# A change to a kernel

A Trainium2 kernel in Tile. Each change is traced through the code before it is run; then its result is given, and at the end why.

## The inputs

From the reference program:

~~~python
D_MODEL = 1024
BATCH = 1
SEQ = 1024
DEPTH = 2
DEC_BATCH = 8
DEC_SEQ = 4
PAST_LEN = 8192
PAGE_SIZE = 128
N_MIXERS = 2
N_A = (DEPTH + 1) // 2
N_B = DEPTH // 2
W_LRU = 1536
N_BLK = 16
BLK_W = W_LRU // N_BLK
CONV_W = 4
LRU_C = 8.0
EXPAND = 128
H_B = D_MODEL // EXPAND
DK_B = EXPAND
DV_B = D_MODEL // H_B
INNER_B = H_B * DK_B
CHUNK = 64
EPS = 1e-6
kernel_name = "hawk_hgrn2_hybrid_step"
_drawn_inputs = setup_inputs
def setup_inputs(seed: int = 0) -> dict:
    key = jax.random.key(seed)
    ks = jax.random.split(key, 24)
    nrm = jax.random.normal
    f32 = jnp.float32
    a_sig = jax.random.uniform(ks[12], (N_A, W_LRU), f32, 0.9, 0.999)
    return {
        "x_prompt": nrm(ks[0], (BATCH, SEQ, D_MODEL), f32),
        "x_sample": nrm(ks[1], (DEC_BATCH, DEC_SEQ, D_MODEL), f32),
        "state_lru_h": 0.5 * nrm(ks[2], (N_A, DEC_BATCH, W_LRU), f32),
        "state_lru_conv": nrm(ks[3], (N_A, DEC_BATCH, CONV_W - 1, W_LRU), f32),
        "state_hgrn": 0.5 * nrm(ks[4], (N_B, DEC_BATCH, H_B, DK_B, DV_B), f32),
        "norm_gain": 1.0 + 0.1 * nrm(ks[5], (DEPTH, D_MODEL), f32),
        "a_w_in": nrm(ks[6], (N_A, D_MODEL, 2 * W_LRU), f32) * D_MODEL ** -0.5,
        "a_conv_w": nrm(ks[7], (N_A, CONV_W, W_LRU), f32) * CONV_W ** -0.5,
        "a_conv_b": 0.01 * nrm(ks[8], (N_A, W_LRU), f32),
        "a_w_r": nrm(ks[9], (N_A, N_BLK, BLK_W, BLK_W), f32) * BLK_W ** -0.5,
        "a_b_r": 0.01 * nrm(ks[10], (N_A, W_LRU), f32),
        "a_w_i": nrm(ks[11], (N_A, N_BLK, BLK_W, BLK_W), f32) * BLK_W ** -0.5,
        "a_b_i": 0.01 * nrm(ks[13], (N_A, W_LRU), f32),
        "a_lambda": jnp.log(a_sig) - jnp.log1p(-a_sig),
        "a_w_out": nrm(ks[14], (N_A, W_LRU, D_MODEL), f32) * W_LRU ** -0.5,
        "b_w_in": nrm(ks[15], (N_B, D_MODEL, 4 * INNER_B), f32) * D_MODEL ** -0.5,
        "b_lb_logits": nrm(ks[16], (DEPTH, INNER_B), f32),
        "b_o_gain": 1.0 + 0.1 * nrm(ks[17], (N_B, INNER_B), f32),
        "b_w_out": nrm(ks[18], (N_B, INNER_B, D_MODEL), f32) * INNER_B ** -0.5,
        "final_gain": 1.0 + 0.1 * nrm(ks[19], (D_MODEL,), f32),
    }
def setup_inputs(seed=0):
    import zlib
    import numpy as np
    out = dict(_drawn_inputs(seed))
    spreads = {}
    factors = {'a_b_r': 24.584, 'a_b_i': 8.0}
    for name, (base, spread) in spreads.items():
        noise = np.random.default_rng([zlib.crc32(name.encode()), seed]).standard_normal(out[name].shape)
        drawn = base * np.exp(spread * noise) if base else spread * noise
        out[name] = __import__('jax').numpy.asarray(drawn.astype(out[name].dtype))
    for name, factor in factors.items():
        out[name] = (out[name] * factor).astype(out[name].dtype)
    return out
~~~

## The kernel

This version passes the check below. Parts that the changes do not touch are left out, as marked.

~~~python
from contextlib import ExitStack
from itertools import chain, cycle, islice
from random import Random
import numpy as np
import concourse.bacc as bacc
import concourse.bass as bass
import concourse.tile as tile
from concourse import mybir
from concourse._compat import with_exitstack
from concourse.bass_utils import run_bass_kernel_spmd
from concourse.masks import make_identity
F32 = mybir.dt.float32
F32R = mybir.dt.float32r
U8 = mybir.dt.uint8
I32 = mybir.dt.int32
AF = mybir.ActivationFunctionType
ALU = mybir.AluOpType
PSUM = bass.MemoryType.PSUM
KB = 5
# ... lines 20 to 30 stand in the diff
D = 1024
SEQ = 1024
NB = 8
NS = 4
TOK = SEQ + NB * NS
CH = 352
NCH = 3
WL = 1536
KD = D // 128
ML = WL // 128
H = 8
EPS = 1e-6
HT, QT = TOK // 2, TOK // 4
Y2 = 10
class Flow:
# ... lines 46 to 52 left out
        self.ops = []
        self.writer = {}
        self.readers = {}
        self.main = None
    def add(self, eng, us, emit, r=(), w=(), prio=5, kb=0, main=False, both=False):
        i = len(self.ops)
        deps = set()
        for k in r:
            if k in self.writer:
                deps.add(self.writer[k])
        for k in w:
            if k in self.writer:
                deps.add(self.writer[k])
            deps.update(self.readers.get(k, ()))
        if main:
            if self.main is not None:
                deps.add(self.main)
            self.main = i
        for k in w:
            self.writer[k] = i
            self.readers[k] = []
        for k in r:
            self.readers.setdefault(k, []).append(i)
        deps.discard(i)
        self.ops.append((eng, us, emit, deps, prio, kb, self.side if eng == "PE" and not main else 0.0, both))
# ... lines 78 to 82 left out
    def plan(self, key, stop=None):
# ... lines 84 to 88 left out
        dma = 0.0
        for i in range(n):
            if not left[i]:
                wait[self.ops[i][0]].append(i)
        starts, ends, took, order = [0.0] * n, [0.0] * n, [0.0] * n, []
        for _ in range(n):
# ... lines 95 to 99 left out
            _, us, _, _, _, kb, _, both = self.ops[i]
# ... lines 101 to 104 left out
            if kb:
                dma = max(dma, t0 + 2.6) + kb / 250.0
# ... lines 107 to 111 left out
            for j in self.after[i]:
                ready[j] = max(ready[j], end + self.lag(i, j))
                left[j] -= 1
                if not left[j]:
                    wait[self.ops[j][0]].append(j)
        last = max(t for t, o in zip(ends, self.ops) if self.until in (None, o[0]))
        return last, starts, ends, order, took
    def back(self, key, took):
# ... lines 120 to 124 left out
        for i in range(n):
            if not left[i]:
                wait[self.ops[i][0]].append(i)
        starts = [0.0] * n
        for _ in range(n):
# ... lines 130 to 137 left out
            for j in deps:
                ready[j] = max(ready[j], t0 + us + self.lag(j, i))
                left[j] -= 1
                if not left[j]:
                    wait[self.ops[j][0]].append(j)
        return starts
    def search(self, best, tries, first):
        rng = Random(1)
        key, late = list(best[1]), [i for i in best[3] if self.ops[i][0] == "PE" and best[1][i] > first + 20.0][0]
        end = best[2][late]
        for _ in range(tries):
            t = rng.uniform(0.0, first)
            near = [i for i, k in enumerate(key) if abs(k - t) < 2.0]
            new = list(key)
# ... lines 152 to 158 left out
        return min(best, self.plan(key), key=lambda g: g[0])
    def run(self, tries=0, first=0.0):
        self.after = [[] for _ in self.ops]
# ... lines 162 to 165 left out
        for _ in range(self.TURNS):
# ... lines 167 to 182 left out
def tile_trunk(ctx: ExitStack, tc: tile.TileContext, xT, prm, hc, w0, wg, wo0, w1, wo1, s_in,
               yT, h_out, c_out, sp_out, ss_out):
    nc = tc.nc
    V, S, G, T, Q = nc.vector, nc.scalar, nc.gpsimd, nc.tensor, nc.sync
    const = ctx.enter_context(tc.tile_pool(name="const", bufs=1))
    wts = ctx.enter_context(tc.tile_pool(name="wts", bufs=2, reuse_waits="tile"))
    chunks = ctx.enter_context(tc.tile_pool(name="chunks", bufs=6, reuse_waits="tile"))
    acts = ctx.enter_context(tc.tile_pool(name="acts", bufs=16))
    work = ctx.enter_context(tc.tile_pool(name="work", bufs=1, reuse_waits="tile"))
    psum = ctx.enter_context(tc.tile_pool(name="psum", bufs=1, space=PSUM))
    def C(name, dt=F32):
        return work.tile([128, TOK], dt, tag="C", bufs=9, name=name)
    R = work.tile([128, 4, TOK], F32, tag="R", name="R")
    P = const.tile([128, NPRM], F32, name="prm_sb")
# ... lines 197 to 199 left out
    def pv(name):
        return P[:, PRM[name][0]:PRM[name][1]]
    def chunk(c):
        return slice(c * CH, (c + 1) * CH)
    def mm3(out, w, xh, xl, first, last, chained=False):
        wh, wl = w
        T.matmul(out, wh, xh, start=first, stop=False, skip_group_check=chained)
        T.matmul(out, wh, xl, start=False, stop=False, skip_group_check=chained)
        T.matmul(out, wl, xh, start=False, stop=last, skip_group_check=chained)
    def run(*gens):
        for g in gens:
            for _ in g:
                pass
    ident = const.tile([128, 128], F32, name="ident")
    make_identity(nc, ident)
    ones = const.tile([128, 128], F32, name="ones")
# ... lines 216 to 222 stand in the diff
        smn[0] += n
        return a
    x1a = [nc.dram_tensor(f"x1a_{m}", (128, TOK), F32, kind="Internal").ap() for m in range(KD)]
    x1d = [nc.dram_tensor(f"x1_{m}", (128, TOK), F32, kind="Internal").ap() for m in range(KD)]
    xn = nc.dram_tensor("xn", (KD, 128, TOK), F32, kind="Internal").ap()
    KR = chunks.tile([128, KB * CH], F32, tag="k", bufs=1, name="k")
    def spans(n):
        return [(a, min(128, n - a)) for a in range(0, n, 128)]
    def norm_sum(sums, acc, n, start, stop):
        for s, (a, u) in zip(sums, spans(n)):
            T.matmul(s[:u], acc[:, a:a + u], ones[:, :1], start=start, stop=stop)
    def new_acts():
        hs, ls = [], []
        for k in range(KD):
# ... lines 237 to 241 left out
    MASK = {}
    for key in (0, 1, 2, 4, 8):
        MASK[key] = const.tile([128, 32], U8, name=f"mask{key}")
    sel = const.tile([128, 32], F32, name="sel")
    bm = const.tile([96, NB], F32, name="bm")
    xh, xl = new_acts()
    with ExitStack() as l0:
        pl = l0.enter_context(tc.tile_pool(name="l0", bufs=1, reuse_waits="tile"))
        fl = Flow("PE")
        def fixed(name, shape, dt=F32, pool=None):
            return (pool or pl).tile(shape, dt, tag=name, name=name)
        def ring(name, n, cols=CH, dt=F32):
            return cycle([(pl.tile([128, cols], dt, tag=f"{name}{i}", name=f"{name}_{i}"), (name, i)) for i in range(n)])
        def banks(tag, n):
            return cycle([(psum.tile([128, 512], F32, tag=tag, bufs=n, name=tag), (tag, i)) for i in range(n)])
        def dma(dst, src, r=(), w=(), prio=5, kb=180, q=Q):
            fl.add("SP" if q is Q else "ACT", 0.45, lambda: q.dma_start(dst, src), r, w, prio, kb * (1.0 if r else 0.75))
        def low(n, dst, src, r, w, prio=5):
            act(n, lambda: S.activation(dst, src, AF.Copy, scale=-1.0), r, w, prio)
            fl.add("POOL", 0.93, lambda: G.dma_start(dst.bitcast(F32), src, accum_op=ALU.add), (*r, *w), w, prio, n / 2)
        def act(n, emit, r, w, prio=5, more=0.0):
            fl.add("ACT", 0.25 + 0.0007 * n + more, emit, r, w, prio)
        def dve(n, emit, r, w, prio=5, both=False):
            fl.add("DVE", 0.13 + 0.0011 * n, emit, r, w, prio, both=both)
        def pool(n, emit, r, w, prio=5):
            fl.add("POOL", 0.1 + 0.00245 * n, emit, r, w, prio)
        def subtract(e, n, b, x, a, r, w, prio):
            emit = lambda: e.tensor_tensor(b, x, a.bitcast(F32), op=ALU.subtract)
            if e is G:
                pool(n, emit, r, w, prio)
            else:
                dve(n, emit, r, w, prio, True)
# ... lines 274 to 281 left out
        raws, his, los = (
            cycle([(wts.tile([128, 512], dt, tag=tag, bufs=n, name="w" + tag), (tag, i)) for i in range(n)])
# ... lines 284 to 286 left out
        ks = [(KR[:, chunk(i)], ("k", i)) for i in range(KB)]
# ... lines 288 to 290 left out
        cs = hct[:, ML * NB:].rearrange("p (m b j) -> p m b j", m=ML, b=NB)
# ... lines 292 to 296 left out
        ST = C("ST")
# ... lines 298 to 307 left out
        def weights(src, n, prio=2, e=G, at=None, q=Q, own=()):
            own = iter(own)
            got = []
            for a in range(0, n, 512):
                m = min(512, n - a)
                raw, *rk = next(own, None) or next(raws)
                if at:
                    (hi, hk), (lo, lk) = ((o[:, a:a + m], k) for o, k in at)
                else:
                    (hi, hk), (lo, lk) = next(his), next(los)
                dma(raw[:, :m], src[:, a:a + m], (), rk, prio, m / 2, q)
                act(m, lambda hi=hi, raw=raw, m=m: S.copy(hi[:, :m], raw[:, :m]), rk, (hk,), prio)
                subtract(e, m, lo[:, :m], raw[:, :m], hi[:, :m], (*rk, hk), (lk,), prio)
                got.append((hi, lo, hk, lk))
            def get(k):
                q = slice((k % 4) * 128, (k % 4 + 1) * 128)
                hi, lo, hk, lk = got[k // 4]
                return hi[:, q], lo[:, q], (hk, lk)
            return get
        def product(w, xs, step=8, more=()):
            ps, pk = next(mm)
            n = len(xs)
            for s in range(0, n, step):
                ks = range(s, min(n, s + step))
                def emit(ks=ks):
                    for k in ks:
                        mm3(ps[:, :CH], w(k)[:2], *xs[k][:2], k == 0, k == n - 1)
                fl.add("PE", 0.48 * len(ks), emit, (*(q for k in ks for q in (*xs[k][2], *w(k)[2])), *more), (pk,), 1, main=True)
            return ps, pk
# ... lines 337 to 350 left out
        def squares(k, x, xk, acc, eng=None, own=None, mult=False):
# ... lines 352 to 360 left out
        def norm(acc, own=None):
# ... lines 362 to 371 left out
            fl.add("POOL", 1.2, lambda: G.tensor_tensor(r[:, :3], r[:, :3], mhalf[:, :3], op=ALU.pow), (rk,), (rk,), 0)
# ... lines 373 to 379 left out
        def scaled_parts(c, k, x, xk, bc, bk, g, gk, e, prio=1):
# ... lines 381 to 552 left out
        def out_last(src):
# ... lines 554 to 588 left out
            own = [next(xos) for _ in range(NXO)]
# ... lines 590 to 605 left out
        def first1(i, c):
# ... lines 607 to 610 left out
            if i == 0:
                o, ok = pairs[1][:, 0, q], [("R", 1, 0, c)]
# ... lines 613 to 621 left out
        warm, wk = next(hg)
        for _ in range(WARM):
# ... lines 624 to 630 left out
        def smalls():
            def v(f, *a, **k):
                seq((("sm",),), 0.5, ("DVE", lambda: f(*a, **k)))
# ... lines 634 to 636 left out
            hbr, hbi, nl, t1, e, z, z2, po = (small(12) for _ in range(8))
# ... lines 638 to 651 left out
            v(V.tensor_scalar, nl, nl, 0.0, None, op0=ALU.max)
            cp, cn = small(12), small(12)
            v(V.scalar_tensor_tensor, cp, po, 2.0, nl, op0=ALU.mult, op1=ALU.add)
            v(V.tensor_scalar, cn, cp, -4.0, None, op0=ALU.mult)
            v(V.tensor_scalar, cp, cp, 2.0, None, op0=ALU.mult)
            hbd = small(8)
            for i, hb in ((0, hbr), (1, hbi)):
                for j in range(3):
                    w = slice(32 * j, 32 * j + 32)
                    v(V.tensor_copy, hbd[w, 4 * i:4 * i + 4], hb[w].rearrange("p (g j) -> p g j", j=3)[:, :, j])
        def smalls1():
            def v(f, *a, **k):
# ... lines 664 to 671 stand in the diff
            seq((("sm1",),), 6, ("ACT", lambda: S.activation(e0, e0, AF.Exp)))
            seq((("sm1",),), 6, ("ACT", lambda: S.activation(e1, e1, AF.Exp)))
            ttv(mx, e0, e1, ALU.add)
            v(V.reciprocal, mx, mx)
            ttv(e0, e0, mx, ALU.mult)
            ttv(e1, e1, mx, ALU.mult)
            ttv(e1, e0, e1, ALU.add)
            ttv(lb, e1, e0, ALU.subtract)
            v(V.tensor_scalar, lc, lb, -0.5, 0.5, op0=ALU.mult, op1=ALU.add)
# ... lines 681 to 686 stand in the diff
            def ttv(o, a, b, op):
                v(V.tensor_tensor, o, a, b, op=op)
            def iota(o, pattern, base, step):
                seq((ks[3][1], ks[4][1], ("masks",)), 6, ("POOL", lambda: G.iota(o, pattern=pattern, base=base, channel_multiplier=step)))
            mi = ks[3][0].bitcast(I32)
            ri, ci = mi[:, :32], mi[:, 32:64]
            lt, xf, mt, m2 = (ks[4][0][:, 32 * i:32 * i + 32] for i in range(4))
            iota(ri, [[0, 32]], 0, 1)
# ... lines 695 to 699 left out
            for key, lo, hi in ((1, 1, 2), (2, 2, 4), (4, 4, 8), (8, 8, 32)):
                v(V.tensor_scalar, mt, xf, float(lo), None, op0=ALU.is_ge)
                ttv(mt, mt, lt, ALU.mult)
                v(V.tensor_scalar, m2, xf, float(hi), None, op0=ALU.is_lt)
                ttv(mt, mt, m2, ALU.mult)
                v(V.tensor_copy, MASK[key], mt)
            v(V.tensor_scalar, MASK[0], xf, 0.0, None, op0=ALU.is_equal)
            v(V.tensor_scalar, sel, xf, 0.0, None, op0=ALU.is_equal)
            bi = mi[:96, :NB]
            bf, bt = lt[:96, :NB], mt[:96, :NB]
            iota(bi, [[0, NB]], 0, 1)
            v(V.tensor_scalar, bi, bi, 31, None, op0=ALU.bitwise_and)
            v(V.tensor_copy, bf, bi)
            iota(bi, [[4, NB]], 0, 0)
            v(V.tensor_copy, bt, bi)
            ttv(bf, bf, bt, ALU.subtract)
# ... lines 716 to 722 stand in the diff
        later = [(), (), [("X", b) for b in range(12, 18)]]
        later += [[(n, i, c) for n in ("yh", "yl") for c in range(NCH)] for i in range(3)]
        ws = []
        free = [(R2[s][:, i, j], ("R", s, i, j)) for s in range(2) for i in range(2) for j in range(3)]
        raw = (halves[1][:8], [slots[i] for i in (1, 4, 7, 2, 5, 8)] + [halves[1][8], free[8]], free[:8])
        g0s = [g0[:, k:k + 1] for k in range(KD)]
        bcs = free[11]
        accs = next(xbs), free[9], free[10]
        VI, XG, MU = (0, 1, 2, 4), (), [(0, k) for k in range(1, 8, 2)]
        rest = [(o[:, a:a + 512], ("a", i, a)) for i, o in enumerate(a_rows) for a in (0, 512)]
        rest += [(ST[:, :512], *(("ST", j, c) for j in range(3) for c in range(2)))]
        raw1 = [(), rest[:1], rest[1:3], rest[3:5], (), ()]
        def begin(c, first, last):
            for i in range(first, last):
# ... lines 737 to 755 left out
            else:
                for k, (x, xk) in enumerate(raw[c]):
                    scaled_parts(c, k, x, xk, bc, bk, g0s[k], ("g0",), G if k % 4 == 3 else V)
        def products(c):
            for i in (2, 0, 1, 3, 4, 5) if c else range(6):
                items[i][1](c, *product(ws[i], xcols(c), 1, more=later[i]), *([] if c else [bcs]))
        smalls()
        begin(0, 0, 2)
        begin(1, 2, 6)
        products(0)
        begin(2, 0, 0)
        for k, (x, xk) in enumerate(raw[0]):
            scaled_parts(0, k, x, xk, *bcs, g0s[k], ("g0",), G if k % 4 == 3 else V, 3)
        products(1)
# ... lines 770 to 776 stand in the diff
        run(project0(gate(1)))
        run(project0(conv(1)))
        gates, rest = project0(gate(2)), out(0, xT, x1a)
        run(islice(gates, 6))
        lru(1)
        run(gates)
        run(project0(conv(2)))
        lru(2)
# ... lines 785 to 794 left out
        dma(c_out, cst.rearrange("p m b j -> p (m b j)"), [("cst", m) for m in range(ML)] + [("cst", m, 1) for m in range(ML)], (), 8)
        dma(h_out, hst.rearrange("p m b -> p (m b)"), [("hst", m) for m in range(ML)] + [("hst", m, 1) for m in range(ML)], (), 8)
# ... lines 797 to 799 left out
        ahead = {i: weights(w1[(3, 2)[i]], 1024) for i in range(2)}
        E = mybir.EngineType
        with tc.manual_schedule(engines={E.PE, E.DVE, E.Activation, E.Pool, E.SP}):
            fl.run(SEARCH, 60.0)
    with ExitStack() as l1:
        p1 = l1.enter_context(tc.tile_pool(name="l1", bufs=1, reuse_waits="tile"))
        fl = Flow(side=0.4)
        banks8 = [next(mm) for _ in range(4)] + [next(hg) for _ in range(4)]
        mm, side, hg = cycle(banks8[:NMM]), cycle(banks8[NMM:4]), cycle(banks8[4:])
        chains = banks8[:2], banks8[2:4]
        ts = cycle(ks)
        TB = {(n, i): fixed(f"t{n}{i}", [128, 2, 4, QT], F32R, p1) for n in (2, 3, 4) for i in range(2)}
        ls2 = [fixed(f"land{i}", [128, CH], F32, p1) for i in range(1)]
        at = fixed("attn", [128, 8, 128], F32, p1)
        ad = fixed("attnd", [128, 8, 32], F32, p1)
        as2 = fixed("attns", [32, 2, 32], F32, p1)
        ab = fixed("ab", [128, 288], F32, p1)
        ssq = fixed("ssq", [128, 9], F32, p1)
        gp = fixed("gp", [128, 2, 16], F32, p1)
        si = fixed("si", [128, NB, 128], F32, p1)
        kst = fixed("kst", [96, 128], F32R, p1)
        vst = fixed("vst", [96, 128], F32R, p1)
        vts = fixed("vts", [32, 128], F32, p1)
        ons = fixed("ons", [32, 128], F32, p1)
        os_ = fixed("os", [128, 128], F32, p1)
        rst = fixed("rst", [128, 9], F32, p1)
        krep, vrep = (fixed(o, [128, 96], F32, p1) for o in ("krep", "vrep"))
        vb = fixed("vb", [96, NB // 2, 128], F32R, p1)
        kt = fixed("kt", [128, 8, 128], F32, p1)
        on = kt
        SG = [rows[1 + 2 * (h % 2)] for h in range(H)]
        ATK = [("at", 0), *(("at", u, i) for u in (1, 2) for i in range(2))]
        Bs, Gs, B2, VT, Gc = a_rows[0], ST, rows[2], rows[0], rows[4]
        vt = rows[5][:, :1024].rearrange("p (n d) -> p n d", n=8)
        SA = a_rows[1]
        for o, n, keys in ((at, 1024, ATK), (ad, 256, [("ad",)]), (as2, 64, [("as", 0), ("as", 1)]),
                           (ab, 288, [("ab",)])):
            pool(0.3 * n, lambda o=o: G.memset(o, 0.0), (), keys, 3)
        dve(9, lambda: V.memset(ssq, 1.0), (), [("ssq", i) for i in range(3)], 3)
        def pe(us, emit, r, w):
            fl.add("PE", us, emit, r, w, 1, main=True)
        def two(*name):
            return [(*name, i) for i in range(2)]
        def arow(h, i):
            return (R[:, 1], eight("A1")) if i else (R[:, 0 if h % 2 else 2], eight("A", h % 2))
        def brow(h, i):
            return (Bs, eight("B")) if i else (B2, eight("B2"))
        GK = [("G", x) for x in range(4)]
        def eight(*name):
            return [(*name, i, x) for i in range(2) for x in range(4)]
        def inherit(new, olds):
            fl.readers.setdefault(new, []).extend(i for k in olds for i in (*fl.readers.get(k, ()), *([fl.writer[k]] if k in fl.writer else [])))
        CUTS = sorted({0, QT, HT, HT + QT, *(c * CH for c in range(NCH)), *(a for a, _ in OUT)}) + [TOK]
        def ykeys(m, a, n):
            return [("Y", m, i) for i, (u, v) in enumerate(zip(CUTS, CUTS[1:])) if u < a + n and v > a]
# ... lines 855 to 877 left out
        def scale(h, level, i, o):
# ... lines 879 to 914 left out
        def levels01(h, s, sk):
            av = R[:, 0:2] if h % 2 else R[:, 1:3]
            B, bk = brow(h, 1)
# ... lines 918 to 993 left out
                def emit(i=i, ps=ps):
                    for n in range(4):
                        a = (4 * i + n) * 128
                        T.transpose(ps[:, n * 128:(n + 1) * 128], row[:, a:a + 128], ident)
# ... lines 998 to 1002 left out
        def samples(o, ok, s, sk, a, dss, key, low, whole=None):
# ... lines 1004 to 1011 left out
        def values(h, parts, s=None, sk=None):
# ... lines 1013 to 1036 left out
                def emit(i=i, ps=ps):
                    for n in range(4):
                        T.matmul(ps[:, n * 128:(n + 1) * 128], kt[:, 4 * i + n, :], vt[:, 4 * i + n, :], start=True, stop=True)
# ... lines 1040 to 1076 left out
        def outs(h, s, sk):
            A, ak = arow(h, 0)
            got = []
            for i in range(2):
                ps, pk = next(hg)
                def emit(i=i, ps=ps):
                    for n in range(4):
                        m = 4 * i + n
                        o = ps[:, n * 128:(n + 1) * 128]
                        T.matmul(o, at[:, m, :], vt[:, m, :], start=True, stop=m == 0)
                        if m:
                            T.matmul(o, A[:, m * 128:(m + 1) * 128], SA[:, (m - 1) * 128:m * 128], start=False, stop=True)
# ... lines 1089 to 1110 left out
                fl.add("POOL", 0.85, lambda r=r: G.tensor_tensor(rst[:, r], rst[:, r], mhalf[:, r], op=ALU.pow),
                       (("rst", i),), (("rst", i),), 2)
# ... lines 1113 to 1118 left out
        def gated(h, s, sk):
            got = []
            for i in range(2):
                ps, pk = next(hg)
                def emit(i=i, ps=ps):
                    for n in range(4):
                        T.transpose(ps[:, n * 128:(n + 1) * 128], on[:, 4 * i + n, :], ident)
                pe(0.45, emit, (("kt", i),), (pk,))
                got.append((ps, pk, i * 512, 512))
            o = s[:, 384:416]
            pe(0.17, lambda: T.transpose(o, ons, ident[:32, :32]), (("on", 2),), (sk,))
# ... lines 1130 to 1140 stand in the diff
        def burst2(h):
            s = next(side)
            run(together([*([levels24(h, *s)] if h < H else []), *([states(h - 1, *s), advance(h - 1, 0)] if h else [])]))
        def burst3(h):
            s = next(hg)
            run(together([*([outs(h - 1, *s), advance(h - 1, 1)] if h else []), *([levels816(h, *s)] if h < H else [])]))
        def burst4(h):
            s = next(hg)
            run(together([*([gated(h - 1, *s)] if h else []), *([levels3264(h, *s), values(h, (0,))] if h < H else [])]))
        def parted(n, e, hi, lo, x, xk, hk, lk):
            act(n, lambda: S.copy(hi, x), xk, hk, 3)
            subtract(e, n, lo, x, hi, (*hk, *xk), lk, 3)
        def build():
            part = lambda k, a: xn[k:k + 4, :, a:a + QT].rearrange("k p n -> p k n")
            halves_ = (rows[3][:], ykeys(1, 0, TOK)), (SA[:], [("SA", 0), ("SA", 1)]), (R[:, 3], [("R3", 0), ("R3", 1)])
            for x in range(2):
# ... lines 1157 to 1161 left out
                for n, o, ok, y, yk, z in ((3, A, ak, B, bk, part(4, a)), (2, C_, ck, A, ak, None), (4, B, bk, C_, ck, None)):
# ... lines 1163 to 1170 left out
                    hk, lk = ([("T", n, i, j, x) for j in range(4)] for i in (0, 1))
                    flat_ = lambda i: TB[n, i][:, x].rearrange("p j n -> p (j n)")
                    parted(4 * QT, V, flat_(0), flat_(1), o, ok, hk, lk)
        def build1():
            spare = cycle([(rows[3], ykeys(1, 0, TOK)), (SA, [("SA", 0), ("SA", 1)])])
            for j in range(4):
                t, tk = next(spare)
                hk, lk = ([("T", 1, i, j, x) for x in range(2)] for i in (0, 1))
# ... lines 1179 to 1185 left out
        def operand(p, j, x):
            if p in (1, 2, 3, 5):
                k, a = {1: (j, 0), 2: (j + 4, 0), 3: (j + 4, HT), 5: (j, HT)}[p]
                q = slice(a + x * QT, a + x * QT + QT)
                keys = [("T", 1, i, j, x) for i in range(2)] if p == 5 else [("x", p, j, x)]
# ... lines 1191 to 1193 left out
        def seven(h, a, b, order, at=()):
            nonlocal rawq, places
            bursts, passed, postponed = iter(at), 0, []
# ... lines 1197 to 1204 left out
            slot = dict(zip(("11", "21", "22", "12", "s"), rawq))
# ... lines 1206 to 1209 left out
            steps = [int(c) for c in order if c.isdigit()]
            named = {1: "11", 2: "12", 3: "12", 4: "22", 5: "s", 6: "11", 7: "21"}
            freed, parts = [], {}
            def split(p):
                (raw, rk), (hi, hk), (lo, lk) = slot[named[p]], next(his), next(los)
                act(512, lambda: S.copy(hi, raw), (rk,), (hk,), 2)
                low(512, lo, raw, (rk,), (lk,), 2)
                parts[p] = hi, lo, (hk, lk)
                if p not in (1, 2):
                    freed.append(slot[named[p]])
            def combine(o, x, y, op):
                (o, ok), (x, xk), (y, yk) = slot[o], slot[x], slot[y]
                pool(512, lambda: G.tensor_tensor(o, x, y, op=op), (xk, yk), (ok,), 2)
# ... lines 1223 to 1240 left out
            for c in order:
# ... lines 1242 to 1250 left out
                for x in range(2):
                    ps, pk = chains[p in (2, 3, 5)][x]
                    new = p in (1, 2, 5) or apart and p == 3
                    ops = [operand(p, j, x) for j in range(4)]
                    def emit(ps=ps, ops=ops, hi=hi, lo=lo, new=new):
                        for j, (uh, ul, _) in enumerate(ops):
                            w = slice(128 * j, 128 * j + 128)
                            mm3(ps[:, :QT], (hi[:, w], lo[:, w]), uh, ul, new and j == 0, j == 3, True)
                    pe(1.45, emit, (*wk, *(k for o in ops for k in o[2])), (pk,))
                    z = ps[:, :QT], pk
                    first, second = x * QT, HT + x * QT
# ... lines 1262 to 1302 left out
        for h in range(HC):
            order = [item(h, i) for i in ((0, 1, 3, 2) if h else (3, 2))]
# ... lines 1305 to 1307 left out
            ws2 = {} if h else ahead
# ... lines 1309 to 1320 left out
        for i in range(6):
            key = ("s", i)
            inherit(key, [("k", j) for j in range(5) if j * CH < (i + 1) * QT and (j + 1) * CH > i * QT])
            places.append((KR[:, i * QT:i * QT + QT], key))
        places = places[:2], places[2:4], places[4:]
        rawq = [next(raws) for _ in range(NRAW)]
        moves = {}
        for i in range(5 - NRAW):
            key = ("W", i)
            inherit(key, [("R3", 0), ("R3", 1)])
            moves["kt", i] = R[:, 3, i * HT:i * HT + 512], key
            rawq.append((kt[:, 4 * i:4 * i + 4, :].rearrange("p n d -> p (n d)"), ("kt", i)))
        for h in range(HC, H):
# ... lines 1334 to 1417 stand in the diff
                        (SG[6], ykeys(0, 0, TOK))):
            for a in (0, 512):
                key = ("spare", len(spare))
                inherit(key, olds)
                spare.append((o[:, a:a + 512], key))
        accs, sqs, dgs, sb = cycle(spare[:2]), cycle(spare[2:5]), cycle(spare[5:7]), spare[7]
        nr2 = cycle([(fixed(f"nr2{i}", [128, 4], F32, p1), ("nr2", i)) for i in range(2)])
        def roots(n, sums, ready):
            r, rk = next(nr2)
            dg, dk = next(dgs)
            f, u = n // 128, n % 128
            dve(4, lambda: V.memset(r, 1.0), (), (rk,), 0)
            srcs = [(slice(i, i + 1), s[:w]) for i, (s, (_, w)) in enumerate(zip(sums, spans(n)))]
            for q, src in srcs:
# ... lines 1432 to 1434 left out
            fl.add("POOL", 0.85, lambda: G.tensor_tensor(r[:, :w], r[:, :w], mhalf[:, :w], op=ALU.pow), (rk,), (rk,), 0)
# ... lines 1436 to 1450 left out
        def finish(a, n, bc, bk):
            q = slice(a, a + n)
            own = KD - 3 if a else KD
# ... lines 1454 to 1463 left out
        for a, n in OUT:
            q = slice(a, a + n)
            final = a + n == TOK
            cs = [c for c in range(NCH) if c * CH < a + n and (c + 1) * CH > a]
            acc, ak = next(accs)
            for m in range(KD):
                if a and m == RM:
                    dg = summed(*prev[:2], prev[3])
                if a and m == SM:
                    finish(*prev[2:], *spread(prev[3], *dg, True))
                ps, pk = next(mm)
                hi, lo, wk = late[m]
                def emit(ps=ps, hi=hi, lo=lo, q=q, n=n):
# ... lines 1477 to 1483 stand in the diff
                act(n, lambda sq=sq, x=x, n=n: S.activation(sq[:, :n], x, AF.Square), xk, (sk,), 1)
                if final and m >= 4:
                    if m == 4:
                        sums = [(next(hg)) for _ in spans(n)]
                        sumk = [k for _, k in sums]
                        sums = [s[:, :1] for s, _ in sums]
                        fl.add("PE", 0.3, lambda acc=acc, n=n, sums=sums: norm_sum(sums, acc, n, True, False), (ak,), sumk, 0)
                    fl.add("PE", 0.3, lambda sq=sq, n=n, m=m, sums=sums: norm_sum(sums, sq, n, False, m == KD - 1), (sk, *sumk), sumk, 0)
                elif m:
                    pool(n, lambda acc=acc, sq=sq, n=n: G.tensor_tensor(acc[:, :n], acc[:, :n], sq[:, :n], op=ALU.add), (sk, ak), (ak,), 1)
            prev = acc, ak, a, n
        spin, wk = next(mm)
        for _ in range(6):
# ... lines 1497 to 1505 left out
def _order():
    o = np.zeros((4, 3, 128), np.int64)
    for g in range(4):
        for j in range(3):
            own = 384 * g + 96 * j + np.arange(96)
# ... lines 1511 to 1521 left out
def kernel(x_prompt, x_sample, state_lru_h, state_lru_conv, state_hgrn, norm_gain, a_w_in, a_conv_w, a_conv_b, a_w_r,
# ... lines 1523 to 1527 left out
    cs = f(state_lru_conv)[0][:, :, od].reshape(NB, 3, ML, 128).transpose(3, 2, 0, 1).reshape(128, 288)
# ... lines 1529 to 1553 left out
    cs = r["out_c_out_dram"].reshape(128, ML, 9, 3).transpose(2, 3, 1, 0).reshape(9, 3, WL)[:, :, inv]
# ... lines 1555 to 1559 left out
~~~

## The check

Each version is built for the chip and then run in the instruction-level simulator with its race detector on. The run must end, and the outputs must be finite and agree with the reference within bounds. A version can fail by a data race, a semaphore race, a deadlock, NaN or inf, wrong values, a read of memory that it has not written, or a refusal by the build. The simulator fills memory that was never written with NaN and refuses most reads of bytes that still belong to an earlier tile. Tile gives a tile its slot at its first write; tiles of one tag take their slots in the order in which the code first writes them, while other ready work may be reordered; a deadlock over slots is found when the kernel is built.

## Change 1, to the kernel above

~~~diff
--- before.py
+++ after.py
@@ -20,11 +20,13 @@
 WARM = 48
 SEARCH = 3000
 NW, NXO, NRAW = 4, 3, 3
-K1 = 5
+K1 = 6
 NMM = 3
+BYDVE = (4, 7)
 HC = 1
 FQ0, FQ, GV = "1267b4b35", "12b675b43", "126b74b53"
-SPOTS, SPOTS0, SPOTS1 = (6, 9, 0, 2), (2, 5, -1, -1), (1, 5, 9, 13, 17, 20)
+SPOTS, SPOTS0 = (6, 9, 0, 2), (2, 5, -1, -1)
+LAST = "12b675b43", "126b74b53", "12b675b43", "1267543"
 K2 = 8 - K1
 RM, SM = 3, 6
 OUT = ((0, 424), (424, 376), (800, 256))
@@ -216,7 +218,7 @@
     V.memset(ones, 1.0)
     mhalf = const.tile([128, 9], F32, name="mhalf")
     V.memset(mhalf, -0.5)
-    sm = const.tile([128, 12 * 16], F32, name="smalls")
+    sm = const.tile([128, 12 * 16 + 8], F32, name="smalls")
     smn = [0]
     def small(n):
         a = sm[:, smn[0]:smn[0] + n]
@@ -664,8 +666,8 @@
                 seq((("sm1",),), 6, ("DVE", lambda: f(*a, **k)))
             def ttv(o, a, b, op):
                 v(V.tensor_tensor, o, a, b, op=op)
-            nonlocal lc, lcn, lbc, hog
-            mx, e0, e1, lb, lc, lcn, lbc, hog = (small(8) for _ in range(8))
+            nonlocal lc, lcn, lbc, hog, hogn
+            mx, e0, e1, lb, lc, lcn, lbc, hog, hogn = (small(8) for _ in range(9))
             ttv(mx, pv("l0"), pv("l1"), ALU.max)
             ttv(e0, pv("l0"), mx, ALU.subtract)
             ttv(e1, pv("l1"), mx, ALU.subtract)
@@ -681,6 +683,7 @@
             v(V.tensor_scalar, lcn, lc, -1.0, None, op0=ALU.mult)
             ttv(lbc, lb, lc, ALU.add)
             v(V.tensor_scalar, hog, pv("og"), 0.5, None, op0=ALU.mult)
+            v(V.tensor_scalar, hogn, pv("og"), -0.5, None, op0=ALU.mult)
         def masks():
             def v(f, *a, **k):
                 seq((ks[3][1], ks[4][1], ("masks",)), 6, ("DVE", lambda: f(*a, **k)))
@@ -716,7 +719,7 @@
             v(V.tensor_scalar, bm, bf, 0.0, None, op0=ALU.is_ge)
             v(V.tensor_scalar, bt, bf, 3.0, None, op0=ALU.is_le)
             ttv(bm, bm, bt, ALU.mult)
-        hbr = hbi = hbd = cn = cp = lc = lcn = lbc = hog = None
+        hbr = hbi = hbd = cn = cp = lc = lcn = lbc = hog = hogn = None
         items = gate(0) + conv(0, True)
         homes = [None, None, [(X[:, a:a + 1024], ("wx", a)) for a in (12 * CH, 12 * CH + 1024)]]
         homes += [[(o[:, :1024], ("wy", i, o is YH[i])) for o in (YH[i], YL[i])] for i in range(3)]
@@ -770,7 +773,7 @@
         products(2)
         smalls1()
         masks()
-        yd = [nc.dram_tensor(f"yd_{h}", (128, TOK), F32, kind="Internal").ap() for h in range(H - 2)]
+        ysum = nc.dram_tensor("ysum", (3, 128, 7, HT), F32, kind="Internal").ap()
         x1b = [nc.dram_tensor(f"x1b_{m}", (128, TOK), F32, kind="Internal").ap() for m in range(KD)]
         lru(0)
         split_y(0)
@@ -1130,11 +1133,20 @@
             got.append((o, sk, 1024, 32))
             yield
             for ps, pk, a, n in got:
-                w = SG[h][:, a:a + n]
-                dve(n, lambda ps=ps, w=w: V.scalar_tensor_tensor(w, ps, hog[:, h:h + 1], w, op0=ALU.mult, op1=ALU.mult),
-                    (pk,), ykeys(h % 2, a, n), 3)
-            if h < H - 2:
-                dma(yd[h], SG[h], ykeys(h % 2, 0, TOK), (("yd", h),), 4, 528)
+                for u, v in [(0, min(n, HT - a)), (HT - a, n)] if h < K1 and a < HT < a + n else [(0, n)]:
+                    w, z = SG[h][:, a + u:a + v], ps[:, u:v]
+                    by = hogn if h < K1 and (h < 3) == (a + u >= HT) else hog
+                    dve(v - u, lambda z=z, w=w, by=by: V.scalar_tensor_tensor(w, z, by[:, h:h + 1], w, op0=ALU.mult, op1=ALU.mult),
+                        (pk,), ykeys(h % 2, a + u, v - u), 3)
+            if h < K1:
+                j, first, second = h % 3, (SG[h][:, :HT], ykeys(h % 2, 0, HT)), (SG[h][:, HT:], ykeys(h % 2, HT, HT))
+                for add, (x, xk), a, b in ((False, first, 0, 4), (False, second, 4, 5), (True, second, 1, 4)) if h < 3 else \
+                        ((False, first, 5, 6), (False, second, 6, 7), (True, second, 2, 5), (True, first, 3, 4)):
+                    o, i, keys = ysum[j, :, a:b, :], x[:, None, :].to_broadcast([128, b - a, HT]), [("ysum", n, j) for n in range(a, b)]
+                    if add:
+                        fl.add("POOL", 0.93, lambda o=o, i=i: G.dma_start(o, i, accum_op=ALU.add), (*xk, *keys), keys, 4, 264 * (b - a))
+                    else:
+                        dma(o, i, xk, keys, 4, 264 * (b - a))
         def burst1(h):
             s = next(side)
             run(together([*([levels01(h, *s)] if h < H else []), *([keys_(h - 1, *s), values(h - 1, (1,), *s)] if h else [])]))
@@ -1334,84 +1346,151 @@
             seven(h, 0, 1, FQ0 if h == HC else FQ, (lambda h=h: burst3(h - 1), lambda h=h: burst4(h - 1)))
             own_gate(h)
             seven(h, 3, 2, GV, (lambda h=h: burst1(h), lambda h=h: burst2(h)))
-        yh, yl = (list(o[:4]) for o in (xh, xl))
         flat = {k: o.rearrange("p x j t -> p (x j t)") for k, o in TB.items()}
-        for k in ((2, 0), (3, 0), (4, 0), (4, 1)):
-            yh.append(flat[k][:, :TOK])
-            yl.append(flat[k][:, TOK:])
-        for k in range(H):
-            if k < 4:
-                olds = [("x", 1, k, x) for x in range(2)] + [("T", 1, i, k, x) for i in range(2) for x in range(2)]
-            else:
-                n, i = ((2, 0), (3, 0), (4, 0), (4, 1))[k - 4]
-                olds = [("T", n, i, j, x) for j in range(4) for x in range(2)]
+        row_of = {1: (0, 0), 5: (0, HT), 2: (4, 0), 3: (4, HT)}
+        place_of = {1: 0, 5: 1, 6: 2, 4: 3, 7: 4, 2: 5, 3: 6}
+        yh, yl = [None] * H, [None] * H
+        for k, r, ps_ in ((6, 3, (1, 5)), (7, 7, (2, 3))):
+            yh[k], yl[k] = xh[r], xl[r]
+            olds = [("x", p, 3, x) for p in ps_ for x in range(2)] + [("T", 1, i, 3, x) for i in range(2) for x in range(2) if k == 6]
             for o in ("yh", "yl"):
                 for c in range(NCH):
                     inherit((o, k, c), olds)
+        def youts(p):
+            if p in row_of:
+                r, a = row_of[p]
+                pieces = [([o[r + j][:, a:a + HT] for o in (xh, xl)], j, 1) for j in range(3)]
+                olds = lambda j, i: [("x", p, j, x) for x in range(2)] + ([("T", 1, i, j, x) for x in range(2)] if p == 5 else [])
+            else:
+                n = {6: 2, 7: 3, 4: 4}[p]
+                pieces = [([flat[n, i][:, j * HT:j * HT + HT] for i in range(2)], j, 1) for j in range(3)]
+                olds = lambda j, i: [("T", n, i, j, x) for j in range(4) for x in range(2)]
+            for (hi, lo), j, m in pieces:
+                src, sk = ysum[j, :, place_of[p], :], ("ysum", place_of[p], j)
+                hk, lk = ("yo", p, 0, j), ("yo", p, 1, j)
+                inherit(hk, olds(j, 0))
+                inherit(lk, olds(j, 1))
+                fl.add("POOL", 0.6, lambda hi=hi, src=src: G.dma_start(hi, src), (sk,), (hk,), 2, 264)
+                act(HT, lambda hi=hi, lo=lo: S.activation(lo, hi.bitcast(F32), AF.Copy, scale=-1.0), (hk,), (lk,), 2)
+                fl.add("POOL", 0.93, lambda lo=lo, src=src: G.dma_start(lo.bitcast(F32), src, accum_op=ALU.add), (sk, lk), (lk,), 2, 264)
+                youtput[p].append((hi, lo, (hk, lk)))
+        youtput = {p: [] for p in range(1, 8)}
+        for p in map(int, GV.replace("b", "")):
+            youts(p)
         def splits(k, cs, eng):
             for c in cs:
-                if k < H - 2:
-                    x, xk = next(land)
-                    dma(x, yd[k][:, chunk(c)], (("yd", k),), (xk,), 3)
-                    xk = (xk,)
-                else:
-                    x, xk = SG[k][:, chunk(c)], ykeys(k % 2, c * CH, CH)
+                x, xk = SG[k][:, chunk(c)], ykeys(k % 2, c * CH, CH)
                 a, b = yh[k][:, chunk(c)], yl[k][:, chunk(c)]
                 act(CH, lambda a=a, x=x: S.copy(a, x), xk, (("yh", k, c),), 1)
                 subtract(eng, CH, b, x, a, (*xk, ("yh", k, c)), (("yl", k, c),), 1)
-        def yparts(c):
-            return [(yh[k][:, chunk(c)], yl[k][:, chunk(c)], (("yh", k, c), ("yl", k, c))) for k in range(K1)]
-        own = []
-        for i, o in enumerate(ks):
-            key = ("k", i, 1)
-            inherit(key, [("s", j) for j in range(6) if j * QT < (i + 1) * CH and (j + 1) * QT > i * CH])
-            own.append((o[0], key))
-        own.sort(key=lambda o: max(fl.readers.get(o[1]) or [0]))
-        land2 = [(o, ("land", i)) for i, o in enumerate(ls2)]
-        land = chain(land2, own[:3], [(t[:, :CH], k) for t, k in rawq if k[0] == "W"], cycle(own))
-        for c in range(NCH):
-            for k in range(K1):
-                splits(k, (c,), V if k % 3 < 2 else G)
-        splits(5, range(NCH), G)
+        x2 = [Gs, KR[:, :TOK], R[:, 2], R[:, 1], Bs, B2, VT, Gc]
+        old = [GK, [("s", i) for i in range(6)], eight("A", 0), eight("A1"), eight("B"), eight("B2"), [("VT", i) for i in range(4)],
+               [("Gc", l) for l in (1, 2, 4, 8, 16, 32)]]
+        for m in range(KD):
+            for k in ykeys(Y2 + m, 0, TOK):
+                inherit(k, old[m])
+        def seven_out(m, order, at):
+            nonlocal rawq
+            bursts = iter(at)
+            u = 384
+            slot = {n: (t[:, :u], k) for n, (t, k) in zip(("11", "21", "22", "12", "s"), rawq)}
+            whole = dict(zip(("11", "21", "22", "12", "s"), rawq))
+            for n, src in (("11", wo1[m][:, :u]), ("12", wo1[m][:, u:2 * u]), ("21", wo1[m + 1][:, :u]), ("22", wo1[m + 1][:, u:2 * u])):
+                t, k = slot[n]
+                dma(t, src, (), (k,), 2, u / 2)
+            for i in (m, m + 1):
+                dma(x2[i], x1d[i], (), ykeys(Y2 + i, 0, TOK), 3, 528)
+            steps = [int(c) for c in order if c.isdigit()]
+            named = {1: "11", 2: "12", 3: "12", 4: "22", 5: "s", 6: "11", 7: "21"}
+            freed, parts = [], {}
+            def split(p):
+                (raw, rk), (hi, hk), (lo, lk) = slot[named[p]], next(his), next(los)
+                hi, lo = hi[:, :u], lo[:, :u]
+                act(u, lambda: S.copy(hi, raw), (rk,), (hk,), 2)
+                if p in BYDVE:
+                    subtract(V, u, lo, raw, hi, (rk, hk), (lk,), 2)
+                else:
+                    low(u, lo, raw, (rk,), (lk,), 2)
+                parts[p] = hi, lo, (hk, lk)
+                if p not in (1, 2):
+                    freed.append(whole[named[p]])
+            def combine(o, x, y, op):
+                (o, ok), (x, xk), (y, yk) = slot[o], slot[x], slot[y]
+                pool(u, lambda: G.tensor_tensor(o, x, y, op=op), (xk, yk), (ok,), 2)
+            split(1)
+            split(2)
+            combine("s", "21", "22", ALU.add)
+            combine("21", "11", "21", ALU.subtract)
+            combine("11", "s", "11", ALU.subtract)
+            combine("12", "11", "12", ALU.subtract)
+            n22, k22 = slot["22"]
+            act(u, lambda: S.activation(n22, n22, AF.Copy, scale=-1.0), (k22,), (k22,), 2)
+            for p in steps[2:NW]:
+                split(p)
+            apart = steps.index(3) < steps.index(5)
+            def add(i, a, z, op):
+                o, ok = x2[i][:, a:a + QT], ykeys(Y2 + i, a, QT)
+                dve(QT, lambda: V.tensor_tensor(o, o, z[0], op=op), (z[1], *ok), ok, 0)
+            for c in order:
+                if not c.isdigit():
+                    next(bursts)()
+                    continue
+                p = int(c)
+                if p == steps[-1]:
+                    rawq = [(o, k) for o, k in freed]
+                hi, lo, wk = parts[p]
+                for x in range(2):
+                    ps, pk = chains[p in (2, 3, 5)][x]
+                    new = p in (1, 2, 5) or apart and p == 3
+                    ops = [(a[:, x * QT:x * QT + QT], b[:, x * QT:x * QT + QT], k) for a, b, k in youtput[p]]
+                    def emit(ps=ps, ops=ops, hi=hi, lo=lo, new=new):
+                        for j, (uh, ul, _) in enumerate(ops):
+                            w = slice(128 * j, 128 * j + 128)
+                            mm3(ps[:, :QT], (hi[:, w], lo[:, w]), uh, ul, new and j == 0, j == 2, True)
+                    pe(1.09, emit, (*wk, *(k for o in ops for k in o[2])), (pk,))
+                    z = ps[:, :QT], pk
+                    first, second = x * QT, HT + x * QT
+                    if p == 1:
+                        add(m, first, z, ALU.add)
+                    elif p == 2:
+                        add(m, first, z, ALU.subtract)
+                    elif p == 6:
+                        add(m, second, z, ALU.add)
+                    elif p == 7:
+                        add(m + 1, second, z, ALU.add)
+                    elif p == 4:
+                        add(m + 1, first, z, ALU.add)
+                    else:
+                        if p == 5:
+                            add(m + 1, second, z, ALU.subtract)
+                        if p == 3 or apart:
+                            add(m, second, z, ALU.subtract)
+                n = steps.index(p) + NW
+                if n < 7:
+                    split(steps[n])
+        def then(*fs):
+            return lambda: [f() for f in fs]
+        ends_ = [lambda: burst3(H - 1), then(lambda: burst4(H - 1), lambda: splits(6, range(NCH), V)), lambda: burst1(H), lambda: burst2(H),
+                 lambda: burst3(H), then(lambda: burst4(H), lambda: splits(7, range(NCH), V))]
+        for i, order in enumerate(LAST):
+            seven_out(2 * i, order, ends_[2 * i:2 * i + 2])
         side = cycle(banks8[NMM:4])
         raws = cycle([r for r in rawq if r[1][0] == "raw"])
-        x2 = [Gs, R[:, 3], R[:, 2], R[:, 1], Bs, B2, VT, Gc]
-        old = [GK, [("W", i) for i in range(5 - NRAW)], eight("A", 0), eight("A1"), eight("B"), eight("B2"), [("VT", i) for i in range(4)],
-               [("Gc", l) for l in (1, 2, 4, 8, 16, 32)]]
-        last = {s: f for s, f in zip(SPOTS1, (lambda: burst3(H - 1), lambda: burst4(H - 1), lambda: burst1(H), lambda: burst2(H),
-                                            lambda: burst3(H), lambda: burst4(H)))}
-        ws2 = {}
-        for n, (m, c) in enumerate([(m, c) for c in range(NCH) for m in range(2)] + [(m, c) for m in range(2, KD) for c in range(NCH)]):
-            if m not in ws2:
-                at_ = None
-                if m < 2:
-                    at_ = [(flat[m + 2, 1][:, i * 640:i * 640 + 640], ("wt", m, i)) for i in range(2)]
-                    for _, k in at_:
-                        inherit(k, [("T", m + 2, 1, j, x) for j in range(4) for x in range(2)])
-                ws2[m] = weights(wo1[m][:, :128 * K1], 128 * K1, at=at_)
-                for k in ykeys(Y2 + m, 0, TOK):
-                    inherit(k, old[m])
-            x, xk = x2[m][:, chunk(c)], ykeys(Y2 + m, c * CH, CH)
-            dma(x, x1d[m][:, chunk(c)], (), xk, 3)
-            ps, pk = product(ws2[m], yparts(c), 8 if m > 1 else 1)
-            dve(CH, lambda x=x, ps=ps: V.tensor_tensor(x, ps[:, :CH], x, op=ALU.add), (pk, *xk), xk, 0)
-            if n in last:
-                last[n]()
-                if n == SPOTS1[1]:
-                    splits(6, range(NCH), V)
-                if n == SPOTS1[5]:
-                    splits(7, range(NCH), V)
         nl = 128 * K2
         late = []
         for m in range(KD):
-            row = (xh, xl)[m // 4][4 + m % 4]
-            hi, lo, hk, lk = row[:, :nl], row[:, nl:2 * nl], ("late", m, 0), ("late", m, 1)
-            for k in (hk, lk):
-                inherit(k, [("x", p, m % 4, x) for p in (2, 3) for x in range(2)])
             raw, rk = next(raws)
+            if m < 6:
+                row = flat[2 + m // 2, m % 2]
+                hi, lo, hk, lk = row[:, 3 * HT:3 * HT + nl], row[:, 3 * HT + nl:3 * HT + 2 * nl], ("late", m, 0), ("late", m, 1)
+                for k in (hk, lk):
+                    inherit(k, [("T", 2 + m // 2, m % 2, j, x) for j in range(4) for x in range(2)])
+            else:
+                (hi, hk), (lo, lk) = next(his), next(los)
             dma(raw[:, :nl], wo1[m][:, 128 * K1:], (), (rk,), 1, nl / 2)
-            act(nl, lambda hi=hi, raw=raw: S.copy(hi, raw[:, :nl]), (rk,), (hk,), 1)
-            pool(nl, lambda hi=hi, lo=lo, raw=raw: G.tensor_tensor(lo, raw[:, :nl], hi.bitcast(F32), op=ALU.subtract), (rk, hk), (lk,), 1)
+            act(nl, lambda hi=hi, raw=raw: S.copy(hi[:, :nl], raw[:, :nl]), (rk,), (hk,), 1)
+            pool(nl, lambda hi=hi, lo=lo, raw=raw: G.tensor_tensor(lo[:, :nl], raw[:, :nl], hi[:, :nl].bitcast(F32), op=ALU.subtract),
+                 (rk, hk), (lk,), 1)
             late.append((hi, lo, (hk, lk)))
         spare = []
         for o, olds in ((R[:, 0], eight("A", 1)), (SA, [("SA", i) for i in range(2)]), (rows[5], [("vt", i) for i in range(2)]),
@@ -1477,7 +1556,7 @@
                     for k in range(K2):
                         w = slice(128 * k, 128 * k + 128)
                         mm3(ps[:, :n], (hi[:, w], lo[:, w]), yh[K1 + k][:, q], yl[K1 + k][:, q], k == 0, k == K2 - 1)
-                pe(9 * n / 2200, emit, (*wk, *((o, K1 + k, c) for o in ("xh", "xl") for k in range(K2) for c in cs)), (pk,))
+                pe(3 * K2 * n / 2200, emit, (*wk, *((o, K1 + k, c) for o in ("yh", "yl") for k in range(K2) for c in cs)), (pk,))
                 x, xk = x2[m][:, q], ykeys(Y2 + m, a, n)
                 dve(n, lambda x=x, ps=ps, n=n: V.tensor_tensor(x, ps[:, :n], x, op=ALU.add), (pk, *xk), xk, 0)
                 sq, sk = next(sqs) if m else (acc, ak)
~~~

### Trace

1. Hunks in order.
 - Constants: `K1 = 6` (so `K2 = 2`), `BYDVE`, `LAST`; `SPOTS1` goes.
 - `sm` grows by 8 columns; `smalls1` adds `hogn`, which holds -0.5 times `og`.
 - DRAM `yd` becomes `ysum`, (3, 128, 7, HT).
 - `gated`: signed halves of `SG[h]`, then plain and accumulating DMAs into `ysum`.
 - Output projection: `youts` loads sums into `xh`/`xl` and `TB`; `splits` reads only `SG`; the `x2` homes and their `inherit` calls move up front; `seven_out` runs four times with the last bursts inside; `late` moves to the fourth slab of `TB`.
 - `OUT` loop: the product's time and its keys change from `"xh"`, `"xl"` to `"yh"`, `"yl"`.

2. Small columns. `smalls` takes 8*12 + 2*12 + 8 = 128. `smalls1` now takes 9*8 = 72. The total is 200 = 12*16 + 8, so no slice runs off the end. `nonlocal` and the outer `= None` line both name `hogn`.

3. Halves in `gated`. HT is 528. For a=0, n=512 there is one piece. For a=512, n=512 the pieces are (0,16) and (16,512), split at column 528. For a=1024, n=32, `a < HT` is false, so one piece. The sign `(h < 3) == (a + u >= HT)` gives +B11 and -B12 for h<3, and -B21 and +B22 for h=3..5. `scalar_tensor_tensor` still has a single PSUM input, which the Trainium skill's PSUM page allows for VectorE.

4. Are the seven sums right? For h<3, places 0..3 take B11, place 4 takes -B12, and places 1..3 add -B12. For h>=3, place 5 takes -B21, place 6 takes B22, places 2..4 add B22, and place 3 adds -B21. The result is 0: B11; 1: B11-B12; 2: B11-B12+B22; 3: that minus B21; 4: B22-B12; 5: -B21; 6: B22. `place_of` gives these to products 1, 5, 6, 4, 7, 2, 3.

5. Weights and recombination. `s`=A21+A22, `21`=A11-A21, `11`=S2, `12`=S2-A12, `22`=-A22. With order 1,2,6,7,5,4,3: chain 0 holds P1, then P1+P6, then +P7, then minus A22·T4. These go to m first, m second, m+1 second and m+1 first. Chain 1 holds -P2 (subtracted into m first), then a new -P5 (subtracted into m+1 second), then -P5-P3 (subtracted into m second). `apart` is False in all four orders. The algebra matches the seven-product scheme for C11, C12, C21 and C22.

6. DMA legality. The broadcast source `x[:, None, :].to_broadcast(...)` repeats, which the Trainium skill's DMA page allows; each destination element is named once. Accumulating DMAs and `G.dma_start(hi, src)`, a cast to float32r if `hi` has that type, are issued from GpSimd, as that page requires. Accumulates on one `("ysum", n, j)` key are chained through reader and writer, so two of them never overlap in the plan.

7. Are the `ysum` writers added before `youts`? The loop's last trip h=7 calls `burst4(6)`, hence `gated(5)`. So heads 0..5 are all stored before `youts` is called. Heads 6 and 7 go through `splits` after `burst4(7)` and `burst4(8)`, which call `gated(6)` and `gated(7)`. This closes.

8. Space of the new homes. `flat` is 2*4*264 = 2112 columns = 4*528. `youts` uses slabs 0..2, and `late` uses 1584 to 1584+512 = 2096. Rows 3 and 7 of `xh`/`xl` go to `yh[6]` and `yh[7]`; `youts` uses rows 0..2 and 4..6. No overlap. `KR` has 1760 columns against the 1056 that `x2[1]` needs.

9. Burst count. `LAST` has b counts 2, 2, 2, 0, and `ends_[6:8]` is empty. `next(bursts)` never runs dry.

10. The `x2` homes. `x2 = [Gs, KR[:, :TOK], R[:, 2], R[:, 1], Bs, B2, VT, Gc]`, and the loop `for k in ykeys(Y2 + m, 0, TOK): inherit(k, old[m])` now runs for every m before the first `seven_out`. Does `inherit` follow later users? Its line is `fl.readers.setdefault(new, []).extend(i for k in olds ...)`. It copies the readers and the writer that exist at that moment, so it is a snapshot.

11. Who uses these rows afterwards? `ends_[0]` is `burst3(H - 1)`, which calls `outs(6)` and `levels816(7)`. `outs` has `A, ak = arow(h, 0)`; for h=6, even, that is `R[:, 2]` under `eight("A", 0)`. Its emit reads it: `T.matmul(o, A[:, m * 128:(m + 1) * 128], ...)`. This operation joins the flow inside `seven_out(0)`, after the snapshot.

12. The overwrite: `seven_out(2)` adds `dma(x2[i], x1d[i], (), ykeys(Y2 + i, 0, TOK), 3, 528)` with i=2, whose destination is `R[:, 2]`. Its dependencies come only from `fl.writer` and `fl.readers` of `("Y", 12, ...)`, hence the step 10 snapshot. `outs(6)` is not among them, and being added later in the Python does not bind the plan, since `plan` reorders by readiness. The only program-order chain is `main`, and it binds PE operations alone.

13. Did the removed block avoid this? There `inherit(k, old[m])` sat under `if m not in ws2`. So m=2 came at n=6, after the bursts at n=1 and n=5; m=4 at n=12, m=5 at n=15, m=6 at n=18 and m=7 at n=21, each behind the bursts that end the row's use. The move to the front loses exactly those edges.

14. Other rows exposed the same way: `R[:, 1]` is `arow(7, 1)`, and `Bs` and `B2` are `brow(7, ...)`, with `levels816(7)` and `levels3264(7)` still to come. The bodies of those levels are left out; the `outs(6)` case stands on printed lines alone.

15. Would the plan really hoist the DMA? The selection lines of `plan` are left out. The printed part shows an operation entering `wait[...]` once its `left` is zero. SP carries few operations, and the weight loads of later calls wait for raw slots, while this load has only old dependencies. An SP queue filled by readiness would take it during or before `seven_out(0)`, ahead of `outs(6)`, which waits behind PE main products.

16. Consequence. Tile orders accesses as emitted, so there is no race: the load comes first, and `outs(6)` then multiplies residual `x1d` values in place of the scaled queries. Rows written later by a burst would in turn lose the residual. All the data are finite, so the symptom is wrong output.

17. Weighing. The algebra, sizes, sign splits and DMA forms close. The stale dependency snapshot for `x2[2]` and its later rows does not; it depends on the hidden choice rule, but an early load is the natural outcome. A smaller risk is the rounding of the DMA cast into `hi`, which would also show in values. The forecast is finite but wrong outputs.

Verdict before the run: it gives wrong values (chance of passing: 21 in 100).

### Result

The version was refused by the build.

~~~text
AssertionError: assertion failed: out_space == MemoryType::PSUM
  line 1628, in kernel: tile_trunk(tc, *iaps, *oaps)
  line 1579, in tile_trunk: fl.run()
  line 176, in run: self.ops[i][2]()
  line 1132, in <lambda>: pe(0.17, lambda: T.transpose(o, ons, ident[:32, :32]), (("on", 2),), (sk,))
~~~

## Trying a fix

The assertion wants a PSUM output; line 1132 is the transpose of `ons` in `gated`. Its lambda takes `o` from the enclosing call when `fl.run()` calls it, not when `pe` records it. First `o` is `s[:, 384:416]`, a slice of a bank. After the `yield`, for `h < K1`, the changed line `o, i, keys = ysum[...]` rebinds `o` to DRAM, so heads 0 to 5 transpose into `ysum`. A repair must fix the bank slice at record time; `lambda o=o:` does so on one line. The other printed lambdas of `gated` already bind their names. The refusal also hides the stale snapshot of steps 10 to 14: `inherit` must follow the bursts that `seven_out` adds, so it moves beside each `x2` load.

~~~diff
--- before.py
+++ after.py
@@ -1130,5 +1130,5 @@
                 got.append((ps, pk, i * 512, 512))
             o = s[:, 384:416]
-            pe(0.17, lambda: T.transpose(o, ons, ident[:32, :32]), (("on", 2),), (sk,))
+            pe(0.17, lambda o=o: T.transpose(o, ons, ident[:32, :32]), (("on", 2),), (sk,))
             got.append((o, sk, 1024, 32))
             yield
@@ -1387,7 +1387,4 @@
         old = [GK, [("s", i) for i in range(6)], eight("A", 0), eight("A1"), eight("B"), eight("B2"), [("VT", i) for i in range(4)],
                [("Gc", l) for l in (1, 2, 4, 8, 16, 32)]]
-        for m in range(KD):
-            for k in ykeys(Y2 + m, 0, TOK):
-                inherit(k, old[m])
         def seven_out(m, order, at):
             nonlocal rawq
@@ -1400,4 +1397,6 @@
                 dma(t, src, (), (k,), 2, u / 2)
             for i in (m, m + 1):
+                for k in ykeys(Y2 + i, 0, TOK):
+                    inherit(k, old[i])
                 dma(x2[i], x1d[i], (), ykeys(Y2 + i, 0, TOK), 3, 528)
             steps = [int(c) for c in order if c.isdigit()]
~~~

The default argument keeps the PSUM slice, so the assertion should go. Each `x2` load now inherits after the bursts of the earlier `seven_out` calls: rows 2 and 3 after `burst4(7)`, 4 and 5 after `burst2(8)`, 6 and 7 after `burst4(8)`. No tile or count is added. The remaining risk is a fault that the early refusal hid, such as the DMA cast into `hi`, the accumulates into `ysum`, or a bank shared with `side`, whose setting is left out. A pass is more likely than not. Chance of passing: 71 in 100.

The patched version passed the check.

The run confirms both repairs together, not on a chip; the snapshot repair was not tested alone, and whether a plan would hoist an `x2` load over `outs(6)` rests on the selection lines of `plan`, which are left out. The patch cures the refusal and gives up only early `x2` loads. "A repair must fix the bank slice at record time" is too strong: renaming the later `o` also serves. "Already bind their names" misses `h`, captured but never reassigned. `side`, "whose setting is left out", has printed settings to `banks8[NMM:4]` before and after the `seven_out` calls; whether left-out lines set it again between them is not shown.

## Why change 1 failed

The deciding rules are Python's late binding, which the code shows, and that TensorE writes only to PSUM, which the message enforces and the Trainium skill's PSUM page states. Before the change the unbound lambda was safe because no printed line of `gated` assigned `o` again after it was recorded.

On a chip. The build refuses this version, so no program exists and nothing reaches a chip.

The trace in hindsight. Steps 3, 4 and 6 went through `gated` but tested the split, the signs, the sums, the PSUM inputs and the form and order of the DMAs. None asked whether the new `o` was a name that an earlier lambda captures. The deferred transpose has no `o=o`, while the new DMA lambda below it does bind `lambda o=o, i=i`. Reading the two together would have shown the refusal before any run.

Steps 10 to 16 name a second fault, the early `inherit` snapshot for `x2`. The printed lines support the missing edge, but no run showed its effect on outputs. The patched version takes the snapshot inside `seven_out`, so for m=2 it follows the bursts of `seven_out(0)`, `outs(6)` included. Step 17 ranked this scheduler-dependent fault first, while the refusal is certain on every schedule.

Step 1 is also too broad on `late`: only `m < 6` moves to the fourth slab of `TB`, and the last two take `next(his), next(los)`; this has no part in the refusal.

To carry over. When a change adds an assignment to a function that records lambdas for later emission, check each reused name against every lambda or inner `def` recorded there before that assignment runs that captures it without a default argument.
